# A change to a kernel

A Trainium2 kernel in raw Bass. Each change is traced through the code before it is run; then its result is given, and at the end why.

## The inputs

From the reference program:

~~~python
D_MODEL = 1024
BATCH = 1
SEQ = 256
DEPTH = 2
GRID_W = 64
CTX_LEN = 256
HEAD_DIM = 64
MIX_WIDTH = D_MODEL
A_HEADS = 6
A_KV = 2
A_WINDOW = 128
A_BLOCK = 128
B_HEADS = 4
B_KV = 2
B_BLOCK = 128
C_HEADS = 6
NA_KH = 8
NA_KW = 16
D_FF = 2816
ROPE_THETA = 10000.0
EPS = 1e-6
N_MOD = 9
NEG = -1e30
KV_WIDTHS = (A_KV, A_KV, B_KV, B_KV, C_HEADS, C_HEADS)
W_IN_COLS = MIX_WIDTH + sum(KV_WIDTHS) * HEAD_DIM
DEPTH_2 = 1
RWKV_HEADS = 8
RWKV_HEAD_DIM = 64
RWKV_DIM = RWKV_HEADS * RWKV_HEAD_DIM
RWKV_W_LORA = 64
RWKV_A_LORA = 64
RWKV_G_LORA = 128
RWKV_GN_EPS = 64e-5
MLA_HEADS = 8
MLA_Q_LORA = 256
MLA_KV_LORA = 128
MLA_NOPE_DIM = 64
MLA_ROPE_DIM = 32
MLA_V_DIM = 64
MLA_DIM = MLA_HEADS * MLA_V_DIM
ROPE_BASE = 10000.0
DIFF_HEADS = 4
DIFF_QK_DIM = 64
DIFF_V_DIM = 2 * DIFF_QK_DIM
DIFF_DIM = DIFF_HEADS * DIFF_V_DIM
REL_BUCKETS = 32
REL_MAX_DISTANCE = 128
CONV_WIDTH = 3
N_BRANCHES = 3
Q_BLOCK = 128
NORM_EPS = 1e-6
MLA_COLS = MLA_Q_LORA + MLA_KV_LORA + MLA_ROPE_DIM
def setup_inputs(seed=0):
    out = dict(first_inputs(seed))
    for name, value in second_inputs(seed + 1).items():
        if name != "x":
            out[name + "_2"] = value
    return out
def setup_inputs(seed=0):
    import zlib
    import numpy as np
    out = dict(_drawn_inputs(seed))
    spreads = {}
    factors = {'norm_ffn1': 8.0,
     'norm_mix': 8.0,
     'q_norm_glob': 8.0,
     'k_norm_glob': 8.0,
     'sink_win': 8.0,
     'rpb_nbr': 8.0,
     'norm_ffn2': 8.0,
     'b_gate_2': 2.699,
     'rwkv_w2_2': 38.654,
     'rwkv_a0_2': 5.447,
     'rwkv_k_k_2': 22.506,
     'rwkv_k_a_2': 3.374,
     'rwkv_ln_w_2': 16.006,
     'rwkv_ln_b_2': 36.051,
     'mla_q_norm_2': 8.0,
     'mla_kv_norm_2': 7.249,
     'diff_subln_2': 12.447,
     'ffn_conv_b_2': 13.861,
     'norm_ffn_2': 5.307}
    for name, (base, spread) in spreads.items():
        noise = np.random.default_rng([zlib.crc32(name.encode()), seed]).standard_normal(out[name].shape)
        drawn = base * np.exp(spread * noise) if base else spread * noise
        out[name] = jnp.asarray(drawn.astype(out[name].dtype))
    for name, factor in factors.items():
        out[name] = (out[name] * factor).astype(out[name].dtype)
    return out
~~~

## The kernel

This version passes the check below. Parts that the changes do not touch are left out, as marked.

~~~python
import numpy as np
import concourse.bass as bass
from concourse import mybir
from concourse.alu_op_type import AluOpType as ALU
F32 = mybir.dt.float32
F32R = mybir.dt.float32r
I32 = mybir.dt.int32
ACT = mybir.ActivationFunctionType
AX = mybir.AxisListType
P = 128
D = 1024
KC = D // P
S = 256
T = 2 * S
FF = 2816
FC = FF // P
L1 = 2
HD = 64
NMOD = 9
EPS = 1e-6
NEG = -1e30
SLAB = KC * 2 * P
NBR_ROWS = 4
NBR_COLS = 64
NBR_DR = 2 * NBR_ROWS - 1
RPB_W = 31
SKEW = 128
# ... lines 28 to 55 left out
    base = {"win": 0, "glob": 6 * HD, "nbr": 10 * HD}
# ... lines 57 to 74 left out
        self.at, self.n = {}, 0
    def add(self, name, width):
        self.at[name] = self.n
        self.n += width
# ... lines 79 to 107 left out
VC = vector_columns()
def const_columns():
    c = Columns()
    c.add("ident", P)
# ... lines 112 to 118 stand in the diff
    c.add("sub_eps", 1)
    c.add("inv_freq", 1)
    c.add("rope_sign", 1)
    c.kept = c.n
# ... lines 123 to 132 left out
CC = const_columns()
def constants():
    t = np.zeros((P, CC.n), np.float32)
    def put(name, a):
        a = np.asarray(a, np.float32)
        t[:, CC.at[name]:CC.at[name] + a.shape[1]] = a
    p = np.arange(P)
    put("ident", np.eye(P))
# ... lines 141 to 147 stand in the diff
                          (tok % 64).astype(np.float32)[:, None] * inv], 1)
    put("cos", np.cos(ang).T[p % 32])
    put("sin", np.sin(ang).T[p % 32] * np.where(p % 64 < 32, -1.0, 1.0)[:, None])
# ... lines 151 to 155 left out
    kc = np.arange(NBR_COLS)[None, :]
# ... lines 157 to 178 left out
class Phase:
    def __init__(self, name, n, tiles, mod=0):
        self.name, self.n, self.tiles, self.mod = name, n, tiles, mod
# ... lines 182 to 187 stand in the diff
        m = 1 - l
        out += [Phase(("up1", l), FC, 16, FC * m), Phase(("down1", l), 16, 11, 16 * m), Phase(("in", l), 9, 16),
                Phase(("out", l), 4, 16), Phase(("up2", l), FC, 16, FC * m), Phase(("down2", l), 16, 11, 4 * m)]
    out += [Phase("rwkv_in", 7, 16), Phase("diff_in", 6, 16), Phase("mla_in", 2, 16),
            Phase("gate_in", 12, 16), Phase("branch", 8, 12), Phase("w_o", 4, 16),
            Phase("up_2", FC, 16), Phase("down_2", 16, 11)]
    at = L1 * ADA_PANELS * P * ADA_TILES * P
    g, j = 0, ADA_FIRST
    for p in out:
        p.offset, p.first, p.first_ada = at, g, j
# ... lines 198 to 202 left out
PHASES, STREAM_SIZE = phases()
PHASE = {p.name: p for p in PHASES}
def panel_array(name, inp):
    def tiles(w, cols=None):
# ... lines 207 to 211 left out
    def pairs(t):
        n, p, k, c = t.shape
        return t.reshape(n // 2, 2, p, k, c).transpose(0, 2, 1, 3, 4).reshape(n // 2, p, 2 * k, c)
    def wide(w, cols, width):
        w = np.asarray(w)[:, cols]
        n = w.shape[1] // width
        t = w.reshape(KC, P, n, width).transpose(2, 1, 0, 3)
# ... lines 219 to 225 stand in the diff
    if kind in ("down1", "down2"):
        t = tiles(inp[f"w_ffn{kind[4]}_down"][l])
        return t.reshape(KC, P, 2, 11, P).transpose(0, 2, 1, 3, 4).reshape(16, P, 11, P)
    if kind == "in":
        of = dict(zip("qkv", (q_columns(),) + kv_columns()))
# ... lines 231 to 260 left out
def lay_out(inp):
    stream = np.empty(STREAM_SIZE, np.float32)
# ... lines 263 to 269 left out
    vec = np.zeros((P, VC.n), np.float32)
    def put(name, v, repeat=1):
        v = np.tile(np.asarray(v).reshape(-1), repeat).reshape(-1, P).T
        vec[:, VC.at[name]:VC.at[name] + v.shape[1]] = v
# ... lines 274 to 320 left out
class Engine:
    def __init__(self, nc, queue, name):
        self.q, self.sem, self.n, self.seen = queue, nc.alloc_semaphore(name), 0, {}
    def after(self, *marks):
        for m in marks:
            if m is None:
                continue
            if isinstance(m, list):
                self.after(*m)
                continue
            sem, value = m
            if self.seen.get(sem.name, 0) < value:
                self.q.wait_ge(sem, value)
                self.seen[sem.name] = value
    def do(self, instruction):
        self.n += 1
        instruction.then_inc(self.sem, 1)
        return (self.sem, self.n)
    def last(self):
        return (self.sem, self.n) if self.n else None
class Count:
    def __init__(self, base, step=0, reg=None):
        self.base, self.step, self.reg = base, step, reg
    def plus(self, n):
        v = self.base + n
        return v if self.reg is None else self.reg * self.step + v
    def of(self, table):
        v = table[self.base]
        return v if self.reg is None else self.reg * (table[self.base + self.step] - v) + v
    def static(self):
        return self.reg is None
    def times(self, n):
        return Count(self.base * n, self.step * n, self.reg)
class Stream:
    def __init__(self, nc, e, source, buffers):
        self.nc, self.e, self.source = nc, e, source
        self.raw, self.hi, self.lo = buffers
        self.s_raw = [nc.alloc_semaphore(f"panel_loaded_{i}") for i in range(2)]
        self.s_hi = nc.alloc_semaphore("weights_hi_done")
        self.s_lo = nc.alloc_semaphore("weights_lo_done")
        self.s_ada = nc.alloc_semaphore("ada_panel_multiplied")
# ... lines 362 to 368 stand in the diff
            count[slot] += 16
            self.slot.setdefault(kind, []).append(slot)
# ... lines 371 to 378 stand in the diff
                if k < ph.mod:
                    place("ada", ph.first_ada + k, 1)
    def load(self, kind, n, k, offset, tiles):
        sp, size = self.nc.sync, P * tiles * P
# ... lines 383 to 402 stand in the diff
            lead = 2 if ph.mod in (0, ph.n) else ph.mod + 2
            loops = (ph.n - lead) // 2 if ph.n >= 6 else 0
            for k in range(lead if loops else ph.n):
                panel(Count(k))
            if loops:
                with self.nc.sync.Fori(0, loops) as i:
                    for k in range(2):
                        panel(Count(lead + k, 2, i))
                for k in range(lead + 2 * loops, ph.n):
                    panel(Count(k))
    def panels_done(self, name):
        return PHASE[name].first + PHASE[name].n
    def split(self, ph, j):
        a, v = self.e.A.q, self.e.V.q
        s = Count(ph.first + j.base, j.step, j.reg)
        raw, to, n = self.raw[self.slot["own"][s.base]], s.base % 2, ph.tiles * P
        a.wait_ge(self.s_raw[self.slot["own"][s.base]], s.of(self.there["own"]))
        if not s.static() or s.base >= 2:
            a.wait_ge(self.s_pe, s.plus(-1))
        a.activation(self.hi[to][:, 0:n], raw[:, 0:n], ACT.Copy).then_inc(self.s_hi, 1)
# ... lines 423 to 425 left out
    def split_piece(self, ph, k, piece):
        a, v = self.e.A, self.e.V
        g = ph.first + k
        slot, to, half = self.slot["own"][g], g % 2, ph.tiles * P // 2
        cols = slice(half * (piece // 2), half * (piece // 2) + half)
        if piece == 0:
            a.q.wait_ge(self.s_raw[slot], self.there["own"][g])
# ... lines 433 to 435 left out
        elif piece == 2:
            a.q.activation(self.hi[to][:, cols], self.raw[slot][:, cols], ACT.Copy).then_inc(self.s_hi, 1)
# ... lines 438 to 443 left out
                                  ALU.subtract)
            if piece == 3:
                r.then_inc(self.s_lo, 1)
# ... lines 447 to 453 stand in the diff
        g0 = self.groups
        def group(m):
            par = (g0 + m.base) % 2
            G = Count(g0 + m.base, m.step, m.reg)
            prev = Count(m.base - 1, m.step, m.reg)
            prevG = Count(G.base - 1, m.step, m.reg)
            prev2 = Count(m.base - 2, m.step, m.reg)
            lag2 = second and m.base >= 2
            done = Count(ph.first + m.base * ppg, m.step * ppg, m.reg)
            lag = not m.static() or m.base >= 1
            if lag2:
                second(prev2, par)
            if lag:
                evacuate(prev, 1 - par, prevG, done)
            if lag2:
                third(prev2, par)
            for part in range(ppg):
                nxt = Count(m.base * ppg + part + 1, m.step * ppg, m.reg)
                if nxt.static() and nxt.base == 1 and early:
                    pass
                elif not nxt.static() or nxt.base < ph.n:
                    self.split(ph, nxt)
                elif after is not None:
                    self.split(after, Count(0))
                panel = Count(ph.first + m.base * ppg + part, m.step * ppg, m.reg)
                if m.base * ppg + part < ph.mod:
                    j = Count(ph.first_ada + m.base * ppg + part, m.step * ppg, m.reg)
                    self.ada(j, lag or part > 0)
                pe.wait_ge(self.s_lo, panel.plus(1))
                if part == 0 and (not G.static() or G.base >= 2):
                    pe.wait_ge(self.s_ev, G.plus(-1))
# ... lines 485 to 499 stand in the diff
                group(Count(m))
        m = n_groups - 1
        done = Count(ph.first + ph.n)
# ... lines 503 to 508 left out
        if second:
            second(Count(m), (g0 + m) % 2)
            third(Count(m), (g0 + m) % 2)
# ... lines 512 to 518 stand in the diff
    e.A = Engine(nc, nc.scalar, "act_done")
    e.V = Engine(nc, nc.vector, "dve_done")
    e.G = Engine(nc, nc.gpsimd, "pool_done")
    pe, act, dve = e.T, e.A, e.V
    def sb(name, shape, dt=F32):
        return nc.alloc_sbuf_tensor(name, shape, dt)
    vec = sb("vec", [P, VC.n])
    const = sb("const", [P, CC.kept])
    raw = [sb(f"raw{i}", [P, SLAB]) for i in range(2)]
    whi = [sb(f"whi{i}", [P, SLAB], F32R) for i in range(2)]
    wlo = [sb(f"wlo{i}", [P, SLAB], F32R) for i in range(2)]
# ... lines 530 to 536 left out
    ssq = sb("ssq", [P, T])
    mod = sb("mod", [P, 2, L1 * NMOD * KC])
# ... lines 539 to 544 left out
    banks = [bank_pairs[i // 2][:, 512 * (i % 2):512 * (i % 2) + 512] for i in range(8)]
    tables = [None, CC.kept]
    def cst(name, width=P, k=0):
        o = CC.at[name] + k
        if o >= CC.kept:
            return tables[0][:, o - tables[1]:o - tables[1] + width]
        return const[:, o:o + width]
# ... lines 552 to 554 left out
    class Arena:
        def __init__(self):
            self.at = 0
        def new(self, name, shape, dt=F32):
            size = int(np.prod(shape[1:])) * 4
            t = nc.alloc_sbuf_tensor_at(name, shape, dt, offset=ARENA_AT + self.at)
# ... lines 561 to 656 stand in the diff
        return mod[:, s, o:o + KC]
    def mod_scales(l, n):
        dve.after((s_mod, ada_done[0]))
        for s in range(2):
            name = ("norm_ffn1", "norm_mix", "norm_ffn2")[n]
            mods_ready[0] = dve.do(dve.q.scalar_tensor_tensor(
                out=mod_a[:, l, n, s, :], in0=mod_part(l, 3 * n + 1, s), scalar=1.0, in1=vcol((name, l), 0, KC),
                op0=ALU.add, op1=ALU.mult))
    def mod_gates(l, n):
        dve.after((s_mod, ada_done[0]))
        for s in range(2):
# ... lines 668 to 679 stand in the diff
        par = k.base % 2
        if last and then:
            st.split_piece(PHASE[then], 1, 0)
        if not k.static() or k.base >= 2:
            act.q.wait_ge(s_ss, k.plus(-1))
        src = h[:, c, 0:n] if isinstance(c, int) else h[:, c, 0:n]
# ... lines 686 to 694 left out
        if not k.static() or k.base >= 1:
            dve.q.wait_ge(s_ss, k.plus(0))
        dve.q.tensor_tensor(ssq[:, 0:n], ssq[:, 0:n], prod[par][:, 0:n], ALU.add).then_inc(s_ss, 1)
        if count is None:
            sq_count[0] += 1
# ... lines 700 to 705 stand in the diff
        if then:
            st.split_piece(PHASE[then], 1, 1)
            st.split_piece(PHASE[then], 1, 2)
        pe.after((s_ss, sq_count[0]), loaded, (s_mod, ada_done[0]))
        for t in range(nt):
            pe.q.matmul(banks[5][:, t:t + 1], ssq[:, t * P:(t + 1) * P], cst("ones", 1), start=(t == 0), stop=False)
        tmp, squared = last_square
        pe.after(squared)
        for t in range(nt):
# ... lines 715 to 740 left out
    def clear_squares(n):
        z = dve.do(dve.q.memset(ssq[:, 0:n], 0.0))
        dve.after(z)
    def root_table():
        act.do(act.q.activation(root_warm[:, :], cst("eps", 1), ACT.Sqrt))
    root_warm = sb("root_warm", [P, 1])
    tmp_free = [None, None]
    def norm(streams, coeff, then, twice=False):
        n = streams * S
        rd = norm_scale(n, twice, then)
        scale = banks[4][:, n:2 * n] if twice else banks[4][:, 0:n]
        dve.after(rd, mods_ready[0])
        act.after(mods_ready[0])
        marks = [None] * KC
        hi = [None] * KC
        def lo_part(c):
            dve.after(hi[c])
            marks[c] = dve.do(dve.q.tensor_tensor(u_lo[:, c, 0:n], sil[c % 2][:, 0:n],
                                                  u_hi[:, c, 0:n].bitcast(F32), ALU.subtract))
        for c in range(KC):
            par = c % 2
            dve.after(tmp_free[par])
            a = dve.do(dve.q.tensor_tensor(prod[par][:, 0:n], h[:, c, 0:n], scale, ALU.mult))
            act.after(a, marks[c - 2] if c >= 2 else None)
            on_dve = None
            if streams == 2 and c % 2 == 0:
                A, B = coeff(c, 1)
                dve.after(a, marks[c - 2] if c >= 2 else None, hi[c - 2] if c >= 2 else None)
                on_dve = dve.do(dve.q.tensor_scalar(sil[par][:, S:T], prod[par][:, S:T], A, B, ALU.mult, ALU.add))
            for s in range(1 if on_dve else streams):
                A, B = coeff(c, s)
                b = act.do(act.q.activation(sil[par][:, s * S:(s + 1) * S], prod[par][:, s * S:(s + 1) * S],
                                            ACT.Identity, scale=A, bias=B if B is not None else 0.0))
            tmp_free[par] = [b, on_dve]
            act.after(b, on_dve)
            hi[c] = act.do(act.q.activation(u_hi[:, c, 0:n], sil[par][:, 0:n], ACT.Copy))
            if c >= 1:
                lo_part(c - 1)
        lo_part(KC - 1)
        clear_squares(2 * n if twice else n)
        return marks
    def mod_coeff(l, n):
        return lambda c, s: (mod_a[:, l, n, s, c:c + 1], mod_part(l, 3 * n, s)[:, c:c + 1])
    def three(dst, w, x, start, stop):
        pe.q.matmul(dst, w[0], x[0], start=start, stop=False)
        pe.q.matmul(dst, w[0], x[1], start=False, stop=False)
        return pe.q.matmul(dst, w[1], x[0], start=False, stop=stop)
    def pair_products(par, slot, x, n, ready=None):
# ... lines 789 to 794 left out
        for kc in range(KC):
# ... lines 796 to 800 left out
    def tile_of(slot, t, width=P):
# ... lines 802 to 805 left out
    s_sil = nc.alloc_semaphore("gate_activated")
    s_hh = nc.alloc_semaphore("hidden_hi_done")
    s_hl = nc.alloc_semaphore("hidden_lo_done")
    hidden_count = [0]
    far = Arena()
    hidden = [far.new(f"hidden_{n}", [P, FC, T], F32R) for n in ("hi", "lo")]
    far.at = 0
# ... lines 813 to 815 left out
    def finish_hidden(n, dst, sq0):
        def finish(m, par, G):
            k = Count(sq0 + m.base, m.step, m.reg)
            act.q.wait_ge(st.s_ev, G.plus(1))
            act.q.activation(dst[0][:, at(m), 0:n], prod[par][:, 0:n], ACT.Copy).then_inc(s_hh, 1)
            dve.q.wait_ge(s_hh, k.plus(1))
            dve.q.tensor_tensor(dst[1][:, at(m), 0:n], prod[par][:, 0:n],
                                dst[0][:, at(m), 0:n].bitcast(F32), ALU.subtract).then_inc(s_hl, 1)
        return finish
    def gate_up(name, n, ready, x, hidden):
        h0 = hidden_count[0]
        first = [ready]
        def multiply(par, part, slot):
            return pair_products(par, slot, x, n, first.pop() if first else None)
        def evacuate(m, par, G, done):
            k = Count(h0 + m.base, m.step, m.reg)
            act.q.wait_ge(st.s_pe, at(done))
            if not G.static() or G.base >= 2:
                act.q.wait_ge(st.s_ev, G.plus(-1))
# ... lines 835 to 838 left out
            dve.q.tensor_tensor(prod[par][:, 0:n], sil[par][:, 0:n], banks[2 * par + 1][:, 0:n],
                                ALU.mult).then_inc(st.s_ev, 1)
        st.run(name, multiply, evacuate, finish_hidden(n, hidden, h0), early=name != ("up1", 0))
        hidden_count[0] += FC
    def down(name, n, gates, hidden, then, weight=None):
# ... lines 844 to 854 left out
        def evacuate(m, par, G, done):
            dve.q.wait_ge(st.s_pe, at(done))
            residual(at(m), banks[2 * par], n, lambda s: gates(m, s)).then_inc(st.s_ev, 1)
            act.q.wait_ge(st.s_ev, G.plus(1))
            add_square(at(m), n, count=Count(q0 + m.base, m.step, m.reg),
                       weighted=vec[:, bass.ds(m.plus(VC.at[weight]), 1)] if weight else None,
                       last=m.static() and m.base == KC - 1, then=then)
        st.run(name, multiply, evacuate, ppg=2)
        sq_count[0] += KC - 1
    def residual(m, bank, n, gate, off=0):
# ... lines 865 to 869 left out
    def mod_gate(l, n):
        def gate(m, s):
            if m.static():
# ... lines 873 to 903 stand in the diff
    dist = top.new("distance", [P, 3 * P])
    bucket = top.new("bucket_step", [P, 3 * P])
# ... lines 906 to 908 left out
    top.at = arena_size - MAP_BYTES
    prow = top.new("pos_row", [P, S], I32)
    def bias_map():
        s_pos = nc.alloc_semaphore("positions_loaded")
        pool.after(loaded, pool.last())
        pool.q.dma_start(prow[:, :], ins["pos_row"]).then_inc(s_pos, 16)
        pool.q.dma_start(pcol[:, :], ins["pos_col"]).then_inc(s_pos, 16)
# ... lines 916 to 927 left out
        for hh in range(DH):
            pool.after(z)
            z = pool.do(pool.q.tensor_scalar(rel[:, hh, :], dist[:, :], 0.0, table[:, hh, 0:1], ALU.mult, ALU.add))
        for b, start in enumerate(bucket_starts()):
            for hh in range(DH):
                pool.after(z)
                z = pool.do(pool.q.tensor_scalar(bucket[:, :], dist[:, :], float(start), steps[:, hh, b + 1:b + 2],
                                                 ALU.is_ge, ALU.mult))
                pool.after(z)
# ... lines 937 to 944 stand in the diff
        if l == 0:
            mod_gates(0, 0)
# ... lines 947 to 954 stand in the diff
        ready = norm(2, mod_coeff(l, 1), ("in", l))
        qn = S if last else T
        streams_q = qn // S
        ar = Arena()
# ... lines 959 to 975 left out
        s_tab = nc.alloc_semaphore(f"tables_loaded{l}")
        pool.q.dma_start(tab[:, :], ins["const"][:, CC.kept:CC.at["causal"]]).then_inc(s_tab, 16)
        tab_ready = (s_tab, 16)
        s_nbr = nc.alloc_semaphore(f"nbr_bias_loaded{l}")
# ... lines 980 to 984 left out
        for half in range(2):
            for hh in range(6):
                o = (l * 6 + hh) * NBR_DR * SKEW + NBR_COLS - 1
                src = skew[o:o + NBR_COLS * pitch].rearrange("(c n) -> c n", n=pitch)[:, 0:NBR_DR * SKEW]
                src = src.rearrange("c (r j) -> c r j", j=SKEW)[:, :, 0:NBR_COLS]
                dst = nbr[64 * half:64 * half + 64, hh, half:half + NBR_DR, :]
                pool.q.dma_start(dst, src).then_inc(s_nbr, 16)
# ... lines 992 to 1020 left out
        def in_tile(i):
# ... lines 1022 to 1026 left out
            step = 2 if n == T else 4
# ... lines 1028 to 1211 left out
        marks = [dict() for _ in units]
# ... lines 1213 to 1264 left out
        def normalise(i):
            c, stream, qt = units[i]
# ... lines 1267 to 1274 left out
                m["norm"] = dve.do(dve.q.tensor_scalar(pb, pb, stat[:, k, 3, s:s + 1], None, ALU.mult))
        copied = [None]
        def transposes(i, s):
            c, stream, qt = units[i]
# ... lines 1279 to 1290 left out
            dst = ptb[quad % 2][:, s, :, qt * P:(qt + 1) * P] if not stream else ptb[quad % 2][:, :, 0:nt, qt * P:(qt + 1) * P]
            src = banks[4][:, :].rearrange("p (t q) -> p t q", q=P) if not stream else \
# ... lines 1293 to 1295 left out
        def values(i):
            if i % 2 == 0:
                return
            c, stream, _ = units[i]
# ... lines 1300 to 1309 left out
        def split_y(i):
            if i % 2 == 0:
                return
            c, stream, _ = units[i]
# ... lines 1314 to 1322 left out
        for i in range(len(units) + 4):
# ... lines 1324 to 1339 left out
                split_y(i - 4)
            fill(1.5 * share)
            if i == len(units):
# ... lines 1343 to 1350 stand in the diff
        gate_up(("up2", l), streams * S, ready, u, hid)
        if l == 0:
            for n in range(3):
                mod_scales(1, n)
            mod_gates(1, 0)
            mod_gates(1, 1)
        if last:
            both_gains = sb("both_gains", [P, KC])
            dve.do(dve.q.tensor_tensor(both_gains[:, :], vcol("norm_final", 0, KC), vcol("norm_mix_2", 0, KC), ALU.mult))
# ... lines 1360 to 1368 stand in the diff
                                                  in1=banks[4][:, 0:S], op0=ALU.mult, op1=ALU.mult))
                for c in chunks]
    hidden_free = (st.s_pe, PHASE[("down2", L1 - 1)].first + 16)
    ready = norm(1, lambda c, s: (both_gains[:, c:c + 1], None), "rwkv_in", twice=True)
# ... lines 1373 to 1375 left out
    ar = Arena()
# ... lines 1377 to 1380 left out
    def load(dst, src, *marks):
        s = nc.alloc_semaphore("loaded_" + dst.name.split("_set")[0][:40])
        pool.after(*marks)
        pool.q.dma_start(dst, src).then_inc(s, 16)
        return (s, 16)
    tab2_ready = load(tab[:, :], ins["const"][:, CC.at["causal"]:CC.n], hidden_free)
    first = []
# ... lines 1388 to 1405 left out
    ar.at = CP_at
# ... lines 1407 to 1414 left out
    def place(name, shape, at_, dt=F32):
        return nc.alloc_sbuf_tensor_at(name, shape, dt, offset=ARENA_AT + at_)
# ... lines 1417 to 1431 left out
    s_side = nc.alloc_semaphore("side_panel_evacuated")
# ... lines 1433 to 1444 left out
    def side_quarter(n, q):
        name, k = side_list[n]
        g = PHASE[name].first + k
        slot, b = g % 2, q // 2
# ... lines 1449 to 1452 left out
        for kc in range(4 * (q % 2), 4 * (q % 2) + 4):
# ... lines 1454 to 1462 left out
    def side_evac(n):
        name, k = side_list[n]
        act.q.wait_ge(st.s_pe, PHASE[name].first + k + 1)
# ... lines 1466 to 1700 left out
    for i, src in enumerate((aa, mix)):
# ... lines 1702 to 1730 left out
    for i, (src, dst) in enumerate(((aa[:, :, :], betaT[:, :, :]), (K_, kapT), (V_, vT[:, :, :]))):
# ... lines 1732 to 1886 left out
    for b, at_ in ((0, 0), (1, common_at), (2, smalls_at)):
# ... lines 1888 to 2036 left out
        hh = uu[0]
# ... lines 2038 to 2044 left out
        hh, qt = uu
# ... lines 2046 to 2048 left out
        hh, qt = uu
# ... lines 2050 to 2052 left out
        hh, _ = uu
# ... lines 2054 to 2073 left out
        for hh in range(MH):
# ... lines 2075 to 2093 left out
    def diff_norm():
# ... lines 2095 to 2105 left out
        rows = diff_squares[:, :, :].rearrange("p c (t f) -> p (c t) f", f=P)
# ... lines 2107 to 2119 left out
        hh, qt = uu
# ... lines 2121 to 2124 left out
        hh, qt = uu
        return dve.do(dve.q.tensor_tensor(bank[:, qt * P:(qt + 1) * P], bank[:, qt * P:(qt + 1) * P], cst("causal"), ALU.add))
    def mla_pv(uu, pt, bank):
        hh, _ = uu
# ... lines 2129 to 2167 left out
    s_br = nc.alloc_semaphore("branch_merged")
# ... lines 2169 to 2177 left out
    s_gate = nc.alloc_semaphore("gate_activated_2")
    def branch_evac(m, par, G, done):
# ... lines 2180 to 2184 left out
        if not m.static() or m.base >= 2:
            dve.q.wait_ge(s_hh, hidden_count[0] + m.plus(-1))
# ... lines 2187 to 2193 left out
        dve.q.tensor_tensor(prod[par][:, 0:S], prod[par][:, 0:S], sil[par][:, S:2 * S], ALU.add).then_inc(st.s_ev, 1)
# ... lines 2195 to 2198 left out
    def wo_evac(m, par, G, done):
# ... lines 2200 to 2202 left out
        r.then_inc(st.s_ev, 1)
        act.q.wait_ge(st.s_ev, G.plus(1))
        for b in range(2):
# ... lines 2206 to 2212 stand in the diff
    cv = [nc.alloc_sbuf_tensor_at(f"conv_out{i}", [P, 2, S], F32, offset=ARENA_AT + 49152 + 4096 + 8192 * i) for i in range(2)]
    hid2 = [nc.alloc_sbuf_tensor_at(f"hid2_{i}", [P, FC, S], F32R, offset=ARENA_AT + 22528 * i) for i in range(2)]
    act.after(*over)
# ... lines 2216 to 2218 left out
    s_cu, s_cv, s_tap, s_cs, s_cp = [nc.alloc_semaphore(n) for n in (
# ... lines 2220 to 2225 left out
    def up_evac(m, par, G, done):
        act.q.wait_ge(st.s_pe, at(done))
        if not m.static() or m.base >= 2:
            act.q.wait_ge(s_tap, m.times(4).plus(-4))
# ... lines 2230 to 2235 left out
        r.then_inc(st.s_ev, 1)
        dve.q.wait_ge(st.s_ev, G.plus(1))
        for tap in (1, 0):
            for b in range(2):
                if tap == 0:
                    dve.q.wait_ge(s_tap, m.times(4).plus(1 + b))
# ... lines 2242 to 2244 left out
    def up_product(m, par):
        act.q.wait_ge(s_tap, m.times(4).plus(3))
        act.q.activation(sil[par][:, 0:S], cv[par][:, 0, :], ACT.Silu).then_inc(s_cs, 1)
        dve.q.wait_ge(s_cs, m.plus(1))
        dve.q.wait_ge(s_tap, m.times(4).plus(4))
        if not m.static() or m.base >= 2:
            dve.q.wait_ge(s_hh, Count(h0 + m.base, m.step, m.reg).plus(-1))
        dve.q.tensor_tensor(prod[par][:, 0:S], sil[par][:, 0:S], cv[par][:, 1, :], ALU.mult).then_inc(s_cp, 1)
    def up_hidden(m, par):
# ... lines 2254 to 2257 left out
        dve.q.tensor_tensor(hid2[1][:, at(m), :], prod[par][:, 0:S], hid2[0][:, at(m), :].bitcast(F32),
                            ALU.subtract).then_inc(s_hl, 1)
# ... lines 2260 to 2270 left out
    def down2_evac(m, par, G, done):
        dve.q.wait_ge(st.s_pe, at(done))
        residual(at(m), banks[2 * par], S, lambda s: 1.0).then_inc(st.s_ev, 1)
        act.q.wait_ge(st.s_ev, G.plus(1))
        add_square(at(m), S, count=Count(q0 + m.base, m.step, m.reg), last=m.static() and m.base == KC - 1)
# ... lines 2276 to 2282 stand in the diff
    nc.sync.dma_start(out, h[:, :, 0:S]).then_inc(s_out, 16)
    nc.sync.wait_ge(s_out, 16)
_SHAPES = {}
def kernel(**inputs):
# ... lines 2287 to 2290 left out
    ins = {k[3:]: nc.dram_tensor(k, a.shape, mybir.dt.from_np(a.dtype), kind="ExternalInput").ap()
# ... lines 2292 to 2297 left out
~~~

## The check

Each version is built for the chip and then run in the instruction-level simulator with its race detector on. The run must end, and the outputs must be finite and agree with the reference within bounds. A version can fail by a data race, a semaphore race, a deadlock, NaN or inf, wrong values, a read of memory that it has not written, or a refusal by the build. The simulator fills memory that was never written with NaN and refuses most reads of bytes that still belong to an earlier tile.

## Change 1, to the kernel above

~~~diff
--- before.py
+++ after.py
@@ -112,7 +112,7 @@
     c.add("ones", P)
     c.add("half_ones", P)
     c.add("swap", P)
-    c.add("fold", 2)
+    c.add("fold", 8)
     c.add("eps", 1)
     c.add("eps64", 1)
     c.add("gn_eps", 1)
@@ -141,7 +141,7 @@
     put("ones", np.ones((P, P)))
     put("half_ones", (p[:, None] // 64 == p[None, :] // 64))
     put("swap", (p[:, None] == (p[None, :] ^ 32)))
-    put("fold", np.stack([(p % 32 == s) for s in range(2)], 1))
+    put("fold", np.stack([(p == 32 * q + s) for q in range(4) for s in range(2)], 1))
     tok = np.arange(S)
     inv = (np.float32(10000.0) ** (-np.arange(16, dtype=np.float32) / np.float32(16))).astype(np.float32)
     ang = np.concatenate([(tok // 64).astype(np.float32)[:, None] * inv,
@@ -182,6 +182,7 @@
 ADA_TILES = 16
 ADA_PANELS = 36
 ADA_FIRST = 8
+ADA_PART = 4
 def phases():
     out = []
     for l in range(L1):
@@ -219,7 +220,8 @@
         return t.reshape(n, P, KC * width // P, P)
     kind, l = name if isinstance(name, tuple) else (name, 0)
     if kind == "ada":
-        return wide(inp["w_ada"][l], slice(None), 256)
+        w = np.asarray(inp["w_ada"][l]).reshape(ADA_PART, 2, P, NMOD, D)
+        return w.transpose(3, 0, 2, 1, 4).reshape(ADA_PANELS, P, ADA_TILES, P)
     if kind in ("up1", "up2"):
         f = "ffn" + kind[2]
         return np.concatenate([tiles(inp[f"w_{f}_gate"][l]), tiles(inp[f"w_{f}_up"][l])], 2)
@@ -362,7 +364,6 @@
         self.s_pe = nc.alloc_semaphore("panel_multiplied")
         self.s_ev = nc.alloc_semaphore("group_evacuated")
         self.groups = 0
-        self.used = PHASES
         self.slot, self.there, self.before = {}, {}, {}
         held, count = [None, None], [0, 0]
         def place(kind, n, slot):
@@ -371,8 +372,9 @@
             self.there.setdefault(kind, []).append(count[slot])
             self.before.setdefault(kind, []).append(held[slot])
             held[slot] = (self.s_ada if kind == "ada" else self.s_lo, n + 1)
-        for j in range(ADA_FIRST):
-            place("ada", j, j % 2)
+        self.s_first = [nc.alloc_semaphore(f"first_ada_panel_loaded_{j}") for j in range(ADA_FIRST)]
+        for kind in (self.slot, self.there, self.before):
+            kind["ada"] = [None] * ADA_FIRST
         for ph in PHASES:
             for k in range(ph.n):
                 place("own", ph.first + k, 0 if k < ph.mod else k % 2)
@@ -383,20 +385,20 @@
         slot = self.slot[kind][n.base]
         before = self.before[kind][n.base]
         if before is not None:
-            values = [b and b[1] for b in self.before[kind]]
+            values = [b[1] if b else None for b in self.before[kind]]
             sp.wait_ge(before[0], n.of(values))
         at = k.times(size).plus(offset)
         sp.dma_start(self.raw[slot][:, 0:tiles * P], self.source[bass.ds(at, size)].rearrange("(p n) -> p n", p=P))\
             .then_inc(self.s_raw[slot], 16)
-    def load_all(self):
-        for j in range(2):
-            self.load("ada", Count(j), Count(j), 0, ADA_TILES)
-        with self.nc.sync.Fori(0, ADA_FIRST // 2 - 1) as i:
-            for j in range(2):
-                self.load("ada", Count(2 + j, 2, i), Count(2 + j, 2, i), 0, ADA_TILES)
-        for ph in self.used:
+    def load_first(self, j, dst):
+        size = P * ADA_TILES * P
+        self.nc.sync.dma_start(dst, self.source[j * size:(j + 1) * size].rearrange("(p n) -> p n", p=P))\
+            .then_inc(self.s_first[j], 16)
+    def load_rest(self):
+        for ph in PHASES:
             def panel(k):
-                self.load("own", Count(ph.first + k.base, k.step, k.reg), k, ph.offset, ph.tiles)
+                if ph is not PHASES[0] or not k.static() or k.base > 0:
+                    self.load("own", Count(ph.first + k.base, k.step, k.reg), k, ph.offset, ph.tiles)
                 if k.base < ph.mod:
                     j = Count(ph.first_ada + k.base, k.step, k.reg)
                     self.load("ada", j, j, 0, ADA_TILES)
@@ -447,7 +449,7 @@
     def run(self, name, multiply, evacuate, finish=None, ppg=1, loop=True, second=None, third=None, early=False):
         ph = PHASE[name]
         k = PHASES.index(ph)
-        after = self.used[k + 1] if k + 1 < len(self.used) else None
+        after = PHASES[k + 1] if k + 1 < len(PHASES) else None
         pe = self.e.T.q
         n_groups = ph.n // ppg
         assert ph.n == n_groups * ppg
@@ -485,15 +487,16 @@
                 multiply(par, part, panel.base % 2).then_inc(self.s_pe, 1)
             if lag and finish:
                 finish(prev, 1 - par, prevG)
-        pairs = (n_groups - 4) // 2
-        if loop and pairs >= 2:
+        body = ADA_PART if ph.mod == ph.n and ppg == 1 else 2
+        rounds = (n_groups - 4) // body
+        if loop and rounds >= 2:
             for m in range(2):
                 group(Count(m))
-            with self.nc.Fori(0, pairs, engines=[mybir.EngineType.PE, mybir.EngineType.Activation,
-                                                 mybir.EngineType.DVE]) as i:
-                for u in range(2):
-                    group(Count(2 + u, 2, i))
-            for m in range(2 + 2 * pairs, n_groups):
+            with self.nc.Fori(0, rounds, engines=[mybir.EngineType.PE, mybir.EngineType.Activation,
+                                                  mybir.EngineType.DVE]) as i:
+                for u in range(body):
+                    group(Count(2 + u, body, i))
+            for m in range(2 + body * rounds, n_groups):
                 group(Count(m))
         else:
             for m in range(n_groups):
@@ -512,7 +515,7 @@
         if finish:
             finish(Count(m), (g0 + m) % 2, Count(g0 + m))
         self.groups += n_groups
-def build(nc, ins, out, stop=None, dumps=None):
+def build(nc, ins, out):
     class e:
         pass
     e.T = Engine(nc, nc.tensor, "pe_done")
@@ -561,96 +564,104 @@
             self.at += (size + 31) // 32 * 32
             assert self.at <= arena_size, (name, self.at, arena_size)
             return t
-    s_in = nc.alloc_semaphore("small_inputs_loaded")
+    s_vec, s_const, s_tok = [nc.alloc_semaphore(n) for n in ("vectors_loaded", "constants_loaded", "tokens_loaded")]
+    st = Stream(nc, e, ins["stream"], (raw, whi, wlo))
+    ar = Arena()
+    first_ada = [ar.new(f"first_ada{j}", [P, SLAB]) for j in range(ADA_FIRST)]
     sp = nc.sync
-    sp.dma_start(vec[:, :], ins["vec"]).then_inc(s_in, 16)
-    sp.dma_start(const[:, :], ins["const"][:, 0:CC.kept]).then_inc(s_in, 16)
-    sp.dma_start(h[:, :, :], ins["tokens"]).then_inc(s_in, 16)
-    loaded = (s_in, 48)
+    sp.dma_start(vec[:, :], ins["vec"]).then_inc(s_vec, 16)
+    for j in range(2):
+        st.load_first(j, first_ada[j][:, :])
+    sp.dma_start(h[:, :, :], ins["tokens"]).then_inc(s_tok, 16)
+    sp.dma_start(const[:, :], ins["const"][:, 0:CC.kept]).then_inc(s_const, 16)
+    for j in range(2, 6):
+        st.load_first(j, first_ada[j][:, :])
+    st.load("own", Count(0), Count(0), PHASES[0].offset, PHASES[0].tiles)
+    for j in range(6, ADA_FIRST):
+        st.load_first(j, first_ada[j][:, :])
+    st.load_rest()
+    loaded = [(s_vec, 16), (s_const, 16), (s_tok, 16)]
     s_rpb = nc.alloc_semaphore("rpb_moved")
     rows = L1 * 6 * NBR_DR
     skew = nc.dram_tensor("skew", [(NBR_COLS + 1) * rows * SKEW], F32, kind="Internal").ap()
     pool = e.G
-    ar = Arena()
-    stage = [ar.new(f"rpb_stage{l}", [NBR_COLS, rows // L1, SKEW]) for l in range(L1)]
+    stage = sb("rpb_rows", [rows, SKEW])
     pad = (SKEW - 2) // 2 + 1 - RPB_W // 2 - 1
-    zeroed = [pool.do(pool.q.memset(stage[l][:, :, :], 0.0)) for l in range(L1)]
+    zeroed = pool.do(pool.q.memset(stage[:, :], 0.0))
+    pool.after(zeroed, (st.s_ada, ADA_FIRST))
     n_rpb = 0
     for l in range(L1):
-        pool.after(zeroed[l])
         for hh in range(6):
-            src = ins["rpb"][l, hh, 7 - (NBR_ROWS - 1):7 + NBR_ROWS, :]
-            src = src.rearrange("(o r) w -> o r w", o=1).to_broadcast([NBR_COLS, NBR_DR, RPB_W])
-            pool.q.dma_start(stage[l][:, hh * NBR_DR:(hh + 1) * NBR_DR, pad:pad + RPB_W], src).then_inc(s_rpb, 16)
+            o = (l * 6 + hh) * NBR_DR
+            pool.q.dma_start(stage[o:o + NBR_DR, pad:pad + RPB_W],
+                             ins["rpb"][l, hh, 7 - (NBR_ROWS - 1):7 + NBR_ROWS, :]).then_inc(s_rpb, 16)
             n_rpb += 16
     pool.q.wait_ge(s_rpb, n_rpb)
-    flat = skew[0:NBR_COLS * rows * SKEW].rearrange("(c l n) -> c l n", c=NBR_COLS, l=L1)
-    for l in range(L1):
-        pool.q.dma_start(flat[:, l, :], stage[l][:, :, :].rearrange("p a b -> p (a b)")).then_inc(s_rpb, 16)
-        n_rpb += 16
+    copies = skew[0:NBR_COLS * rows * SKEW].rearrange("(c r n) -> r c n", c=NBR_COLS, r=rows)
+    pool.q.dma_start(copies, stage[:, :].rearrange("r (o n) -> r o n", o=1).to_broadcast([rows, NBR_COLS, SKEW]))\
+        .then_inc(s_rpb, 16)
+    n_rpb += 16
     rpb_in_dram = (s_rpb, n_rpb)
-    pool.q.wait_ge(s_rpb, n_rpb)
-    stage_free = pool.do(pool.q.memset(ssq[:, :], 0.0))
     csil = sb("csil", [P, KC, 32])
     cz = dve.do(dve.q.memset(csil[:, :, :], 0.0))
-    act.after(loaded, cz)
+    dve.after(dve.do(dve.q.memset(ssq[:, :], 0.0)))
+    act.after((s_vec, 16), cz)
     act.do(act.q.activation(csil[:, :, 0], vcol("c", 0, KC), ACT.Silu))
     c_ready = act.do(act.q.activation(csil[:, :, 1], vcol("c_ctx", 0, KC), ACT.Silu))
-    st = Stream(nc, e, ins["stream"], (raw, whi, wlo))
-    if stop is not None:
-        st.used = PHASES[:stop]
-    st.load_all()
     s_row = nc.alloc_semaphore("mod_rows_copied")
     s_fold = nc.alloc_semaphore("mod_rows_folded")
     s_mod = nc.alloc_semaphore("mod_biased")
     inv = sb("inv_norm", [P, T // P])
     diag = sb("inv_norm_diagonal", [P, T])
-    row = [diag[:, 256 * i:256 * i + 256] for i in range(2)]
+    row = diag[:, 0:256]
     ada_done = [0]
-    def ada_fold(j):
-        par = j.base % 2
-        pe.q.wait_ge(s_row, j.plus(1))
-        if not j.static() or j.base >= 2:
-            pe.q.wait_ge(s_mod, j.plus(-1))
+    def ada_fold(x):
+        pe.q.wait_ge(s_row, x.plus(1))
+        if not x.static() or x.base >= 1:
+            pe.q.wait_ge(s_mod, x.plus(0))
         for c in range(2):
-            x = pe.q.matmul(banks[4 + par][:, 2 * c:2 * c + 2], row[par][:, c * P:(c + 1) * P], cst("fold", 2),
-                            start=True, stop=True)
-        x.then_inc(s_fold, 1)
-        dve.q.wait_ge(s_fold, j.plus(1))
-        at_ = j.times(2).plus(0)
-        bias = vec[:, bass.ds(at_ + VC.at[("b_ada", 0)], 2)].rearrange("p (s c) -> p s c", s=1)
-        dve.q.tensor_tensor(mod[:, :, bass.ds(at_, 2)], banks[4 + par][:, 0:4].rearrange("p (c s) -> p s c", s=2),
-                            bias.to_broadcast([P, 2, 2]), ALU.add).then_inc(s_mod, 1)
-    def ada_panel(j, fold=True):
-        par = j.base % 2
-        slot = st.slot["ada"][j.base]
-        pe.q.wait_ge(st.s_raw[slot], j.of(st.there["ada"]))
-        if not j.static() or j.base >= 2:
-            pe.q.wait_ge(s_row, j.plus(-1))
-        for r in range(2):
+            r = pe.q.matmul(banks[7][:, 8 * c:8 * c + 8], row[:, c * P:(c + 1) * P], cst("fold", 8), start=True, stop=True)
+        r.then_inc(s_fold, 1)
+        dve.q.wait_ge(s_fold, x.plus(1))
+        at_ = x.times(KC).plus(0)
+        bias = vec[:, bass.ds(at_ + VC.at[("b_ada", 0)], KC)].rearrange("p (o q c) -> p o q c", o=1, c=2)
+        dve.q.tensor_tensor(mod[:, :, bass.ds(at_, KC)].rearrange("p s (q c) -> p s q c", c=2),
+                            banks[7][:, 0:16].rearrange("p (c q s) -> p s q c", c=2, q=4),
+                            bias.to_broadcast([P, 2, 4, 2]), ALU.add).then_inc(s_mod, 1)
+    def ada_panel(j, weights=None):
+        k = j.base % ADA_PART
+        x = Count(j.base // ADA_PART, j.step // ADA_PART, j.reg)
+        if weights is None:
+            slot = st.slot["ada"][j.base]
+            weights = raw[slot]
+            pe.q.wait_ge(st.s_raw[slot], j.of(st.there["ada"]))
+        if k == 0 and j.base > 0:
+            ada_fold(Count(x.base - 1, x.step, x.reg))
+        for i in range(2):
             for q in range(4):
-                kc = 4 * r + q
-                x = pe.q.matmul(banks[6 + par][32 * q:32 * q + 32, 0:256], csil[:, kc, :],
-                                raw[slot][:, kc * 256:(kc + 1) * 256], start=(r == 0), stop=(r == 1))
-        x.then_inc(st.s_ada, 1)
-        if fold:
-            ada_fold(Count(j.base - 1, j.step, j.reg))
-        dve.q.wait_ge(st.s_ada, j.plus(1))
-        if not j.static() or j.base >= 2:
-            dve.q.wait_ge(s_fold, j.plus(-1))
-        dve.q.tensor_copy(row[par], banks[6 + par][:, 0:256]).then_inc(s_row, 1)
+                r = pe.q.matmul(banks[6][32 * q:32 * q + 32, 0:256], csil[:, 2 * k + i, :],
+                                weights[:, i * D + q * 256:i * D + q * 256 + 256],
+                                start=(k == 0 and i == 0), stop=(k == ADA_PART - 1 and i == 1))
+        r.then_inc(st.s_ada, 1)
+        if k == ADA_PART - 1:
+            dve.q.wait_ge(st.s_ada, j.plus(1))
+            if not x.static() or x.base >= 1:
+                dve.q.wait_ge(s_fold, x.plus(0))
+            dve.q.tensor_copy(row, banks[6][:, 0:256]).then_inc(s_row, 1)
     def ada_last(j):
-        ada_fold(Count(j))
-        ada_done[0] = j + 1
-    st.ada, st.ada_last = ada_panel, ada_last
-    pe.after(loaded, c_ready)
-    dve.after(loaded)
-    ada_panel(Count(0), False)
-    ada_panel(Count(1))
-    with nc.Fori(0, ADA_FIRST // 2 - 1, engines=[mybir.EngineType.PE, mybir.EngineType.DVE]) as i:
-        for j in range(2):
-            ada_panel(Count(2 + j, 2, i))
-    ada_last(ADA_FIRST - 1)
+        if (j + 1) % ADA_PART == 0:
+            ada_fold(Count((j + 1) // ADA_PART - 1))
+        ada_done[0] = (j + 1) // ADA_PART
+    def ada_panels_first():
+        pe.after((s_vec, 16), c_ready)
+        for j in range(ADA_FIRST):
+            pe.q.wait_ge(st.s_first[j], 16)
+            if j == ADA_PART:
+                pe.after((s_const, 16))
+                dve.after((s_vec, 16))
+            ada_panel(Count(j), first_ada[j])
+        ada_last(ADA_FIRST - 1)
+    st.ada, st.ada_last = (lambda j, fold: ada_panel(j)), ada_last
     mods_ready = [None]
     def mod_part(l, x, s):
         o = (l * NMOD + x) * KC
@@ -668,12 +679,10 @@
             mods_ready[0] = dve.do(dve.q.tensor_scalar(mod_g[:, l, n, s, :], mod_part(l, 3 * n + 2, s),
                                                        1.0 if n == 1 else 0.5, None, ALU.mult))
         dve.after(mods_ready[0])
-    mod_scales(0, 0)
     s_sq = nc.alloc_semaphore("square_done")
     s_ss = nc.alloc_semaphore("square_added")
     sq_count = [0]
-    act.after(loaded, stage_free)
-    dve.after(stage_free)
+    act.after(loaded)
     last_square = [None, None]
     def add_square(c, n, count=None, weighted=None, last=False, then=None):
         k = count or Count(sq_count[0])
@@ -700,6 +709,8 @@
     for c in range(KC):
         add_square(c, T, last=(c == KC - 1))
     st.split(PHASES[0], Count(0))
+    ada_panels_first()
+    mod_scales(0, 0)
     split_u = {}
     def norm_scale(n, twice=False, then=None):
         nt = 2 * n // P if twice else n // P
@@ -873,31 +884,6 @@
                 return mod_g[:, l, n, s, m.base:m.base + 1]
             return mod_g[:, l, n, s, bass.ds(m.plus(0), 1)]
         return gate
-    out_sem = nc.alloc_semaphore("stored")
-    n_out = [0]
-    def dump(name, ap, *marks):
-        if dumps is None:
-            return
-        shape = [int(x) for x in ap.shape]
-        d = nc.dram_tensor("dump_" + name, shape, F32, kind="ExternalOutput").ap()
-        dumps.append("dump_" + name)
-        nc.gpsimd.wait_ge(st.s_ev, st.groups) if st.groups else None
-        for eng in (pe, act, dve):
-            pool.after(eng.last())
-        pool.q.wait_ge(s_ss, sq_count[0])
-        if hidden_count[0]:
-            pool.q.wait_ge(s_hl, hidden_count[0])
-        pool.q.dma_start(d, ap).then_inc(out_sem, 16)
-        n_out[0] += 16
-        for eng in (pe, act, dve, pool):
-            eng.q.wait_ge(out_sem, n_out[0])
-    n_used = len(st.used)
-    def reached(name):
-        return PHASES.index(PHASE[name]) < n_used
-    def finish():
-        for n in range(0, 1):
-            pool.q.wait_ge(out_sem, n_out[0])
-        return None
     top = Arena()
     top.at = arena_size - MAP_BYTES
     rel = top.new("rel_bias_map", [P, DH, 3 * P])
@@ -937,8 +923,6 @@
                 z = pool.do(pool.q.tensor_tensor(rel[:, hh, :], rel[:, hh, :], bucket[:, :], ALU.add))
         return z
     for l in range(L1):
-        if not reached(("up1", l)):
-            return finish()
         last = l == L1 - 1
         ready = norm(2, mod_coeff(l, 0), ("up1", l) if l else None)
         gate_up(("up1", l), T, ready, u, hidden)
@@ -947,8 +931,6 @@
             mod_scales(0, 1)
             mod_gates(0, 1)
         down(("down1", l), T, mod_gate(l, 0), hidden, ("in", l))
-        if l == 0:
-            dump("h1", h[:, :, :])
         if l == 0:
             mod_scales(0, 2)
             mod_gates(0, 2)
@@ -1343,8 +1325,6 @@
                 root_table()
         for _ in work:
             pass
-        if not reached(("up2", l)):
-            return finish()
         streams = 1 if last else 2
         ready = norm(streams, mod_coeff(l, 2), ("up2", l))
         hid = hidden_s if last else hidden
@@ -1360,9 +1340,6 @@
         down(("down2", l), streams * S, mod_gate(l, 2), hid, "rwkv_in" if last else ("up1", 1), "norm_final" if last else None)
         if l == 0:
             mod_gates(1, 2)
-        dump(f"h3_{l}", h[:, :, :])
-    if not reached("rwkv_in"):
-        return finish()
     def scaled_rows(gain, rd, chunks=range(KC)):
         dve.after(rd)
         return [dve.do(dve.q.scalar_tensor_tensor(out=h[:, c, 0:S], in0=h[:, c, 0:S], scalar=vcol(gain, c),
@@ -2206,7 +2183,6 @@
             add_square(2 * m.base + b, S, last=(2 * m.base + b == KC - 1), then="up_2")
     root_table()
     st.run("w_o", pair_multiply, wo_evac)
-    dump("xm", h[:, :, 0:S])
     ready = norm(1, lambda c, s: (vcol("norm_ffn_2", c), None), "up_2")
     over = [pe.last(), act.last(), (st.s_pe, st.panels_done("w_o"))]
     cu = [nc.alloc_sbuf_tensor_at(f"conv_in{i}", [P, 2, S + 2], F32, offset=ARENA_AT + 49152 + 8192 * i) for i in range(2)]
@@ -2276,7 +2252,6 @@
     root_table()
     st.run("down_2", down2_multiply, down2_evac, ppg=2)
     sq_count[0] += KC - 1
-    dump("xf", h[:, :, 0:S])
     y = scaled_rows("norm_final_2", norm_scale(S))
     nc.sync.wait_ge(*y[-1])
     s_out = nc.alloc_semaphore("result_stored")
~~~

### Trace

1. Hunks in order.
 - `fold` grows from 2 to 8 columns, with its values.
 - `ADA_PART = 4`. The ada panel is now two 128-row chunks by 1024 columns.
 - Stream: eight `s_first` semaphores; the first eight ada panels leave raw slots; `load_first` and `load_rest` replace `load_all`; `used` goes.
 - `run`: loop body of 4 groups when `ph.mod == ph.n and ppg == 1`.
 - Setup: `s_in` splits in three; `first_ada` in the arena; `stage` becomes [84,128]; one broadcast DMA fills `skew`; the ssq memset moves from Pool to DVE.
 - Ada: accumulation in bank 6, fold in bank 7, one `row` = `diag[:, 0:256]`; `s_row`, `s_fold` and `s_mod` count blocks.
 - The first panels and `mod_scales(0, 0)` move behind the squares and the first split. Dumps and stop code go.

2. Does the panel layout match? The reshape is (4, 2, P, 9, 1024), transposed to (9, 4, P, 2, 1024). Panel j holds vector x = j//4 and row chunks 2k and 2k+1, with k = j%4. The code multiplies `csil[:, 2 * k + i, :]` by `weights[:, i*D + q*256 ...]`, so row 32q+s of bank 6 holds columns 256q onward of stream s. With `fold` column 2q+s picking that row, bank 7 column 8c+2q+s is d = 256q+128c+m. The view "(c q s) -> s q c" lands on mod chunk 8x+2q+c. The bias view (q c) agrees.

3. Loop trips. up1 has first ada 8 and 22 groups: two static (j = 8, 9), rounds = 18//4 = 4, body bases j = 10..13 with step 4, tail j = 26..29. The k values in the body are 2, 3, 0, 1 on every trip, and x steps by 1. down1 has ppg 2, body 2, j = 30 + 2m + part; its loop base 34 has step 4, so k stays fixed there too. up2 runs j = 46..67 with body bases 48..51. down2 takes 68..71 in static groups 0 and 1. The total is 72, or 18 blocks, which equals L1*NMOD.

4. Are modulations ready when used? After the first eight, blocks 0 and 1 are done; `mod_scales(0, 0)` needs x = 1. After up1, 30//4 = 7: x = 0..6 serve uses 2, 3, 4, 5. After down1, 46//4 = 11 serves 7 and 8. After up2, 68//4 = 17 serves up to x = 16. After down2, 18 serves x = 17. Folds issued equal these numbers, since `ada_last` folds only when (j+1)%4 == 0 and other blocks fold at the next k == 0. No wait asks for an increment that is missing.

5. Bank 6 reuse: at k == 0 the PE first folds block x-1, waiting `s_row` >= x, so the DVE copy has finished reading. Bank 7: `s_mod` >= x before fold x. Row: DVE waits `s_fold` >= x before overwriting. In each bank × quadrant, only the block's first matmul has start; the four q outputs sit in four quadrants, and the Trainium skill's PSUM page makes groups in different quadrants independent.

6. Does `row` in `diag` survive a norm? A row is pending only between k = 3 and the next k = 0. Phases before a norm end at j = 7, 45 and 71; 45 has k = 1, and the others fold in `ada_last`. Nothing is pending.

7. Does an open sum survive? Block 11 (j = 44..47) starts in down1 and ends in up2; the "in" phase, attention and "out" run between. Bank 6 must stay untouched through them. Printed users there are banks 4 and 5 in `norm_scale`, bank 4 in `transposes`, and pairs up to 3 via `2 * par`. The remaining bank choices of that stretch are left out, so this stays open; a start=True write into bank 6 would spoil x = 11.

8. Slot tables. With the first eight gone, own 0 and ada 8 have `before` None and counts of 16. Own 1 waits `s_lo` 1; ada 9 waits `s_ada` 9. `load_rest` skips own 0, loaded explicitly, but still loads ada 8. `of` for j base 10 and step 4 uses entries 10 and 14, 64 apart per trip, which is linear because slot 1 carries only ada while k < mod.

9. Deadlock at the start? SP issues vec, panels, tokens, const and own 0 with no wait. DVE and ACT do squares, then the split of own 0 (s_raw[0] >= 16). The PE waits s_vec, `c_ready` and each `s_first`. Pool waits `s_ada` 8, which needs the PE and DVE but nothing of Pool. The chain ends.

10. Moved reads. The fold matrix is first read at j == 4, after `pe.after((s_const, 16))`; the bias follows `dve.after((s_vec, 16))`. Tokens are read by ACT after `loaded`, and `Engine.after` unpacks lists. The removed `dve.after(loaded)` leaves DVE ordered for h through `s_sq`, `s_ss` and `rd`. ssq is zeroed on DVE with a self-wait before the additions.

11. Arena. Eight slabs of 8192 B take 65,536 B, below the 90,112 B that `hidden` needs there. Hidden writes follow `s_pe` of up1, after the PE's ada reads; the later Pool map code follows its `s_ada` wait of 8. `stage` adds 512 B per partition and `const` 24 B; no total can be formed.

12. skew. Rows l*42 + hh*7 + r and 64 copies give the old order c, l, row, column. The DMA reads `stage` after `s_rpb` reaches the row loads' total. A source may repeat, as the Trainium skill's DMA page states, and each destination element is named once.

13. Weighing. Counts, layouts and waits close. The riskiest new access is the block that stays open in bank 6 between j = 45 and 46; the printed lines show no other write to bank 6, but much of that stretch is left out. If it fails, wrong values are the likely form. On the printed evidence the forecast is a narrow pass.

Verdict before the run: it passes the check (chance of passing: 55 in 100).

### Result

The version failed with a data race.

~~~text
PsumBankConflict: PSUM bank conflict (core 0): DVE READ(bank3) and the earlier PE WRITE(bank3) both use PSUM bank 7, partitions 0-31, and nothing orders them: the earlier instruction is PE instruction #79 and engine DVE is only synchronized with PE instructions through #77.
Prior Instruction I-952 :  PE Matmult out=[dt.float32@bank3_set+520:[[1024, 128], [1, 8]]] in=[dt.float32@const_set+512:[[526, 128], [1, 8]], dt.float32@inv_norm_diagonal_set+128:[[512, 128], [1, 128]]] start_tensor_calc=True stop_tensor_calc=True tile_size=(128, 128) tile_position=(0, 0)  update:S[mod_rows_folded]++1
Current Instruction I-954 : DVE TensorTensor wait:S[mod_rows_folded]>=2 out=[dt.float32@mod_set+8:[[288, 128], [144, 2], [1, 8]]] in=[dt.float32@bank3_set+512:[[1024, 128], [1, 2], [2, 4], [8, 2]], dt.float32@vec_set+8:[[886, 128], [0, 2], [1, 8]]] op=AluOpType.add  update:S[mod_biased]++1
~~~

## Trying a fix

The DVE add in `ada_fold` reads bank 7 for block 1 while PE #79 writes it. `ada_last(ADA_FIRST - 1)` folds block 1 and raises `mod_rows_folded` to 2. Then `ada_panel` at j = 8 has k == 0 and `j.base > 0`, so it folds block 1 again, raising the count to 3. The second add still waits for 2, which the first fold supplied, so nothing orders it after #79; DVE knows the PE through #77 only. The new line `if k == 0 and j.base > 0` set this off. The same slip likely recurs at j = 68, after `ada_last` for 67. Each block must be folded once. `ada_done[0]` already holds the number folded at each phase end, so testing it there mends both places; raising the wait would keep a redundant fold and shift every later count.

~~~diff
--- before.py
+++ after.py
@@ -636,5 +636,5 @@
             weights = raw[slot]
             pe.q.wait_ge(st.s_raw[slot], j.of(st.there["ada"]))
-        if k == 0 and j.base > 0:
+        if k == 0 and x.base > ada_done[0]:
             ada_fold(Count(x.base - 1, x.step, x.reg))
         for i in range(2):
~~~

At j = 8 and 68, `x.base` equals `ada_done[0]` (2 and 17), so no second fold is issued. At 4, 12, 32 and 48 it is larger, so pending blocks still fold, including loop bodies, and 18 folds match 18 blocks. `ada_last` already orders the PE after the bank 6 copy. The remaining risk is block 11, open in bank 6 from j = 45 to 46 across attention, whose bank use is partly left out; that weighs heavily. Chance of passing: 50 in 100.

The patched version stopped with an error in the simulator.

~~~text
RuntimeError: I-2850: start=True matmul into bank3 clears the has_written bits of its PSUM bank on partitions 0-127 while an accumulation group is still open there (no stop=True yet): that group's next start=False matmul would overwrite its partial sums instead of accumulating
~~~

### A second try, on top of the first

The double fold no longer shows; a second fault that it hid does. Step 7 left it open: `down1` carries j = 30..45, so block 11 has its start at 44 and its stop at 47, in `up2`. Bank 6 stays open on all partitions through `in`, attention and `out`. I-2850, a start=True matmul into `bank3` over partitions 0-127, is likely in that left-out stretch. `ADA_PART` set this off by letting one sum span four panels. A repair must close the block before that stretch. With 14 panels in `down1`, 22 in `up2` and 6 in `down2`, it ends at j = 43, and the total stays 72. Block 16 then closes in `down2`, so `mod_scales(1, 2)`, which reads x = 16, must follow it. `down2` must unroll, since its third group would otherwise repeat ada panels in the loop.

~~~diff
--- before.py
+++ after.py
@@ -188,6 +188,6 @@
     for l in range(L1):
         m = 1 - l
-        out += [Phase(("up1", l), FC, 16, FC * m), Phase(("down1", l), 16, 11, 16 * m), Phase(("in", l), 9, 16),
-                Phase(("out", l), 4, 16), Phase(("up2", l), FC, 16, FC * m), Phase(("down2", l), 16, 11, 4 * m)]
+        out += [Phase(("up1", l), FC, 16, FC * m), Phase(("down1", l), 16, 11, 14 * m), Phase(("in", l), 9, 16),
+                Phase(("out", l), 4, 16), Phase(("up2", l), FC, 16, FC * m), Phase(("down2", l), 16, 11, 6 * m)]
     out += [Phase("rwkv_in", 7, 16), Phase("diff_in", 6, 16), Phase("mla_in", 2, 16),
             Phase("gate_in", 12, 16), Phase("branch", 8, 12), Phase("w_o", 4, 16),
@@ -490,5 +490,6 @@
         body = ADA_PART if ph.mod == ph.n and ppg == 1 else 2
         rounds = (n_groups - 4) // body
-        if loop and rounds >= 2:
+        mixed = 2 * ppg < ph.mod < (2 + body * rounds) * ppg
+        if loop and rounds >= 2 and not mixed:
             for m in range(2):
                 group(Count(m))
@@ -1331,5 +1332,5 @@
         gate_up(("up2", l), streams * S, ready, u, hid)
         if l == 0:
-            for n in range(3):
+            for n in range(2):
                 mod_scales(1, n)
             mod_gates(1, 0)
@@ -1340,4 +1341,5 @@
         down(("down2", l), streams * S, mod_gate(l, 2), hid, "rwkv_in" if last else ("up1", 1), "norm_final" if last else None)
         if l == 0:
+            mod_scales(1, 2)
             mod_gates(1, 2)
     def scaled_rows(gain, rd, chunks=range(KC)):
~~~

Ada panels now end at 29, 43, 65 and 71. Only blocks 7 and 16 cross a phase boundary, each from an up phase straight into its down phase, with no norm between. `down1` loops panels 4 to 11, all below 14; load leads become 16 and 8, with linear tables. Blocks ready are 2, 7, 11, 16 and 18, enough for every use. Risks are a left-out line that assumes the old split, another bank 6 user, and faults still hidden later in the kernel. Chance of passing: 71 in 100.

The patched version passed the check.

The pass confirms that one fold per block and a closed bank 6 cure both faults; it was not run on a chip. Which left-out line issued I-2850 was a guess and stays unshown. The message does not name the open group either: that it was block 11 follows from the panel counts, and the pass agrees with it. "A repair must close the block before that stretch" is too strong: holding the sum in a bank where nothing else starts a group meanwhile would do as well. "`down2` must unroll" is too strong: three static groups before a shorter loop would also do. The patch gives up the loop in layer 0's `down2` and moves two ada panels there from `down1`, whose load loop also goes, since a `lead` of 16 leaves no rounds. The repeat expected at j = 68 would now fall at j = 44, where the same test stops it.

## Why change 1 failed

Two rules decide. A wait for at least a count orders what follows only behind the increments it counted; an extra one leaves it and every later wait on that semaphore one short. Before the change, `self.ada(j, lag or part > 0)` passed `fold` as false for a phase's first panel, whose predecessor `ada_last` had folded. The new `(lambda j, fold: ada_panel(j))` drops that argument, and `j.base > 0` does not replace it.

The Trainium skill's PSUM page gives the second rule: a matmul that starts a group clears the written-bits of its whole bank in the quadrants it writes, so an open group's next matmul overwrites its partial sum. Formerly each ada panel started and stopped its own sum, and nothing stayed open between phases.

A chip could be harmed by both (not run). By the same page, a TensorE write that meets a VectorE read in one bank and quadrant raises `PSUM_COLLISION` and can return wrong data. The lost partial sum would give wrong numbers with no error.

The trace in hindsight. Step 4 went wrong: "Folds issued equal these numbers, since `ada_last` folds only when (j+1)%4 == 0 and other blocks fold at the next k == 0." It assumed that the two places shared the blocks between them. Writing out the call at j = 8, with x - 1 = 8 // 4 - 1 = 1, would have shown the block that `ada_last` had just folded.

Step 5's waits for bank 7 and for `row` fail with it: they hold only if `s_mod` and `s_fold` equal the number of blocks folded. Its bank 6 wait, on `s_row`, and its point on quadrants stand. Step 6's "Nothing is pending" misses that the repeat reads `row`, part of `diag`, after a norm. Step 13's "Counts, layouts and waits close" falls with these.

Step 7 found the second fault and named its rule, but left it open, and step 13 still forecast a narrow pass. A sum held open across phases whose bank choices cannot be read should weigh against a pass. In the patched version down1 ends at j = 43, a block boundary, and nothing is carried across.

To carry over. When a deferred step gets a flush at phase ends, run the first panel after each flush by hand, and check that the deferred call skips what the flush did; one extra increment lets every later wait for a count on that semaphore pass one increment early. When a sum comes to span several panels, list the blocks that straddle a phase boundary and what else may start a group in their bank meanwhile.
